# A change to a kernel

A Trainium2 kernel in Tile. Each change is traced through the code before it is run; then its result is given, and at the end why.

## The inputs

From the reference program:

~~~python
D_MODEL = 1024
BATCH = 1
SEQ = 256
DEPTH = 2
BRANCH_WIDTH = D_MODEL // 2
N_BRANCHES = 4
ATT_HEADS = 8
ATT_KV_HEADS = 2
ATT_HEAD_DIM = BRANCH_WIDTH // ATT_HEADS
ROT_DIM = ATT_HEAD_DIM // 4
ROPE_THETA = 500000.0
IDX_HEADS = 4
IDX_HEAD_DIM = 64
INDEX_TOPK = 256
Q_BLOCK = 128
RWKV_HEAD = 64
RWKV_HEADS = BRANCH_WIDTH // RWKV_HEAD
RWKV_DECAY_LORA = 32
RWKV_A_LORA = 32
RWKV_GATE_LORA = 96
RWKV_GN_EPS = 64e-5
POOL_WINDOWS = (2, 4, 8, 16)
POOL_GROUPS = len(POOL_WINDOWS)
POOL_GROUP_DIM = BRANCH_WIDTH // POOL_GROUPS
RET_HEADS = 8
RET_KEY_DIM = BRANCH_WIDTH // 2 // RET_HEADS
RET_VALUE_DIM = BRANCH_WIDTH // RET_HEADS
RET_CHUNK = 128
RET_THETA = 10000.0
RET_GN_EPS = 1e-6
D_FF = 4 * D_MODEL
NORM_EPS = 1e-5
A_COLS = (ATT_HEADS * ATT_HEAD_DIM, ATT_KV_HEADS * ATT_HEAD_DIM, ATT_KV_HEADS * ATT_HEAD_DIM,
          IDX_HEADS * IDX_HEAD_DIM, IDX_HEAD_DIM, IDX_HEADS)
C_COLS = (BRANCH_WIDTH,)
N_A = sum(A_COLS)
N_B = sum(B_COLS)
N_C = sum(C_COLS)
def setup_inputs(seed=0):
    out = dict(first_inputs(seed))
    for name, value in second_inputs(seed + 1).items():
        if name != "x":
            out[name + "_2"] = value
    return out
def setup_inputs(seed=0):
    import zlib
    import numpy as np
    out = dict(_drawn_inputs(seed))
    spreads = {}
    factors = {'rwkv_w2': 2.946,
     'rwkv_a0': 2.865,
     'rwkv_k_k': 2.706,
     'norm_mix_2': 6.007,
     'norm_ffn_2': 4.68,
     'gdn_a_log_2': 3.624,
     'gdn_o_norm_2': 8.0,
     'mla_q_norm_2': 8.0,
     'mla_kv_norm_2': 8.0,
     'final_norm_2': 2.958}
    for name, (base, spread) in spreads.items():
        noise = np.random.default_rng([zlib.crc32(name.encode()), seed]).standard_normal(out[name].shape)
        drawn = base * np.exp(spread * noise) if base else spread * noise
        out[name] = jnp.asarray(drawn.astype(out[name].dtype))
    for name, factor in factors.items():
        out[name] = (out[name] * factor).astype(out[name].dtype)
    return out
~~~

## The kernel

This version passes the check below. Parts that the changes do not touch are left out, as marked.

~~~python
import math
from contextlib import ExitStack
import numpy as np
import concourse.bacc as _bacc
import concourse.bass as bass
import concourse.tile as tile
from concourse import mybir
from concourse.bass_utils import run_bass_kernel_spmd
import concourse._compat as _compat
def _quiet(*args, **kwargs):
    pass
_compat.warn_once_per_call_stack = _quiet
# ... lines 13 to 17 left out
F = mybir.dt.float32
R = mybir.dt.float32r
# ... lines 20 to 24 left out
OP = mybir.AluOpType
AX = mybir.AxisListType
PSUM = bass.MemoryType.PSUM
P = 128
S = 256
# ... lines 30 to 37 left out
def chunks_t(w):
    k, n = w.shape
    return w.reshape(2, 4, P, n // 256, 256).transpose(3, 0, 2, 1, 4).reshape(-1, P, 4, 256)
# ... lines 41 to 52 left out
def constants():
    p = np.arange(P)
    h8 = np.arange(8)
    ident = np.eye(P)
# ... lines 57 to 97 left out
MODS = (([(0, 0, 32)], 5.0), ([(0, 32, 48), (1, 0, 8)], 6.6), ([(1, 8, 24)], 8.0), ([(1, 24, 48)], 4.0))
# ... lines 99 to 107 left out
PV2 = _lay([("nm", 8), ("nf", 8), ("mb", 48), ("gd", 2), ("cv", 48), ("on", 1), ("qn", 4), ("kn", 2)])
def pack(a):
# ... lines 110 to 117 left out
    qcols = np.concatenate([rng(A + h * 64, 64) for h in hp])
# ... lines 119 to 122 left out
    fc = np.concatenate(fc)
    tc_ = np.concatenate([qcols, rng(A + 512, 256), rng(A + 768, 256), rng(Dd, 1024)])
    o["wf"] = f(np.stack([chunks_f(w_in[l][:, fc]) for l in range(L)]))
    o["wt"] = f(np.stack([chunks_t(w_in[l][:, tc_]) for l in range(L)]))
    pvs, sms = [], []
    for l in range(L):
        mu = a["rwkv_mu"][l]
        m = lambda s, n: mu[s - B:s - B + n]
        mu1 = np.concatenate([m(gd0, 96), m(wd0, 32)])[:, None]
        mu2 = np.zeros((P, 1), np.float32)
        mu2[:32, 0] = m(ad0, 32)
        pvs.append(np.concatenate([
# ... lines 135 to 137 left out
            cols(a["ret_gn_g"][l]), cols(a["gate_b"][l].reshape(-1)), cols(a["mlp_norm_g"][l])], 1))
        sm = np.zeros((P, 1536), np.float32)
# ... lines 140 to 142 left out
        sm[:, 1024:] = a["pool_w"][l].transpose(1, 0, 2).reshape(P, 512)
        sms.append(sm)
    o["pv1"] = f(np.stack(pvs))
    o["sm1"] = f(np.stack(sms))
    wb = a["w_branch"].reshape(L, 4, W, D).copy()
    rows = np.concatenate([rng(h * 64, 64) for h in hp])
    wb[:, 0] = wb[:, 0][:, rows]
    o["wb"] = f(wb.reshape(L, 4, 4, P, 4, 2, P).transpose(0, 1, 4, 3, 5, 2, 6))
# ... lines 151 to 153 left out
    o["x"] = f(a["x"].reshape(S, D))
    o["pos"] = f(np.stack([a["positions"].reshape(S), a["positions_2"].reshape(S)]).astype(np.int32)
                 .reshape(2, 2, P).transpose(2, 0, 1))
    o["fin1"] = f(a["final_norm_g"].reshape(1, D))
    o["cst"], o["cst1"], o["msk"] = CARR, LARR, MARR
    o["c"] = f(a["c_2"].reshape(1, D))
    o["modw"] = f(a["mod_w_2"].reshape(L, D, 48, P).transpose(0, 2, 3, 1))
    hw = a["hy_w_in_2"][0]
    ba = np.zeros((D, P), np.float32)
    ba[:, 0:4] = hw[:, 2048:2052]
    ba[:, 32:36] = hw[:, 2052:2056]
    o["hyf"] = f(np.concatenate([chunks_f(ba), chunks_f(hw[:, :2048])], 0))
# ... lines 166 to 177 stand in the diff
    o["wq"] = f(np.stack([chunks_f(a["peer_w_q_2"][l]) for l in range(L)]))
    o["sk"] = f(a["peer_sub_keys_2"].reshape(L, 2, 8, P, P).transpose(0, 1, 4, 2, 3))
    o["pu"] = f(a["peer_u_2"].reshape(L, P, P, 8, P).transpose(0, 1, 4, 3, 2))
    o["pw"] = f(a["peer_v_2"].reshape(L, P, P, D))
    o["fin2"] = f(cols(a["final_norm_2"]))
    pv = []
    for l in range(L):
# ... lines 185 to 189 left out
        d["cv"] = a["gdn_conv_2"][0].reshape(4, 12, P).transpose(2, 1, 0).reshape(P, 48)
        d["on"] = cols(a["gdn_o_norm_2"][0])
        d["qn"] = cols(a["mla_q_norm_2"][0])
        d["kn"] = cols(a["mla_kv_norm_2"][0])
        pv.append(np.concatenate([d[k] for k in PV2 if k != "_n"], 1))
    o["pv2"] = f(np.stack(pv))
    return o
class Plan:
    LAG = 0.3
    def __init__(s, tc):
# ... lines 200 to 203 left out
        s.last = 0.0
        s.floor = 0.0
        s.after = {}
# ... lines 207 to 211 left out
    def alloc(s, key, bufs, ap):
# ... lines 213 to 221 left out
        q.append(name)
# ... lines 223 to 239 left out
    def cost(s, eng, op, out, ins):
        n = max([out.free_size()] + [x.free_size() for x in ins])
        if eng == "PE":
            n = out.free_size()
            if op == "matmul" and ins[-1].dtype == R:
# ... lines 245 to 278 left out
        on = [x for x in aps if x.tensor.name in s.born]
# ... lines 280 to 293 left out
                s.seen.setdefault(x.tensor.name, {})[s.box(x)] = f + (0.0 if eng == "PE" else s.LAG)
        s.last = max(s.last, f + s.LAG)
# ... lines 296 to 317 left out
        s.tensor = Noted(plan, nc.tensor, "PE")
# ... lines 319 to 322 left out
class K:
    def __init__(s, ctx, tc, I, O, upto):
        s.ctx, s.tc, s.I, s.O, s.upto = ctx, tc, I, O, upto
        s.plan = Plan(tc)
# ... lines 327 to 333 left out
    def pool(s, name, bufs=1, space=None, ctx=None):
        kw = dict(space=space) if space is not None else {}
        return (ctx or s.ctx).enter_context(s.tc.tile_pool(name=name, bufs=bufs, **kw))
    def t(s, pool, shape, dt=F, tag="t", bufs=None):
        s.n += 1
        kw = dict(bufs=bufs) if bufs is not None else {}
        y = pool.tile(shape, dt, tag=tag, name=f"{tag}_{s.n}", **kw)
        s.plan.alloc((id(pool), tag), bufs or (4 if pool in (s.pmm, s.psm) else 1), y)
        return y
    def mm(s, shape=(P, 512)):
        return s.t(s.pmm, list(shape), F, "mm")
    def sm(s, shape=(P, 512)):
        return s.t(s.psm, list(shape), F, "sm")
    def load_w(s, src, shape):
        if s.pre:
            return s.pre.pop(0)
        nc = s.nc
        n = 1
        for k in shape:
            n *= k
        raw = s.t(s.ring, [P, 1024], F, "raw", bufs=s.RAW)[:, :n]
        hi = s.t(s.ring, [P, 1024], R, "hi", bufs=s.HI)[:, :n]
        lo = s.t(s.ring, [P, 1024], R, "lo", bufs=s.HI)[:, :n]
        nc.sync.dma_start(raw, src)
        nc.scalar.copy(hi, raw)
        s.count += 1
        eng = nc.gpsimd if s.count % 4 < s.POOL4 else nc.vector
        eng.tensor_tensor(lo, raw, hi.bitcast(F), op=OP.subtract)
        v = lambda x: x.rearrange("p (a b) -> p a b", b=shape[-1]) if len(shape) == 2 else \
            x.rearrange("p (a b c) -> p a b c", b=shape[1], c=shape[2])
        return v(hi), v(lo)
    def mm3(s, out, lh, ll, rh, rl, start, stop):
        m = s.nc.tensor.matmul
        m(out, lh, rh, start=start, stop=False)
        m(out, lh, rl, start=False, stop=False)
        m(out, ll, rh, start=False, stop=stop)
    def split(s, hi, lo, src, eng=None):
        s.nc.scalar.copy(hi, src)
        s.nc.vector.tensor_tensor(lo, src, hi.bitcast(F), op=OP.subtract)
    def rsqrt(s, out, v, tmp, wide=None):
        nc = s.nc
        nc.vector.tensor_scalar(out.bitcast(I32), v.bitcast(I32), -0.5, 1597463007.0, op0=OP.mult, op1=OP.add)
        for i in range(3):
            nc.vector.scalar_tensor_tensor(tmp, out, -0.5, out, op0=OP.mult, op1=OP.mult)
            nc.vector.tensor_tensor(tmp, tmp, v, op=OP.mult)
            if i == 2 and wide is not None:
                m = wide.shape[-1]
                w = lambda x: x.to_broadcast(list(x.shape[:-1]) + [m])
                nc.vector.scalar_tensor_tensor(wide, w(tmp), 1.5, w(out), op0=OP.add, op1=OP.mult)
            else:
                nc.vector.scalar_tensor_tensor(out, tmp, 1.5, out, op0=OP.add, op1=OP.mult)
    def setup(s):
        nc, I = s.nc, s.I
        s.RAW, s.HI = 3, 3
        s.count, s.POOL4 = 0, 0
        s.pst = s.pool("pst")
# ... lines 390 to 395 left out
        s.ss = [None, None]
# ... lines 397 to 403 left out
        s.ident = s.c["ident"]
# ... lines 405 to 407 left out
        nc, I = s.nc, s.I
# ... lines 409 to 444 left out
        nc, I = s.nc, s.I
# ... lines 446 to 459 left out
    def rstd(s, t, eps):
        nc = s.nc
        v, h, y, z = (s.t(s.pst, [P, 1], F, f"rs{i}", bufs=2) for i in range(4))
        ss = s.ss[t]
# ... lines 464 to 470 left out
    def norm_T(s, pool, eps, scale, bias=None, pre=()):
        nc = s.nc
        hi = s.t(s.pst, [P, 8, S], R, "hT", bufs=1)
        lo = s.t(s.pst, [P, 8, S], R, "lT", bufs=1)
        ps = [s.mm((P, 2, S)) for k2 in range(4)]
        for t in range(2):
            rs = s.rstd(t, eps)
# ... lines 478 to 505 left out
        nc, I = s.nc, s.I
# ... lines 507 to 516 left out
    def final(s, fw, eps, out=None):
        nc = s.nc
        for t in range(2):
            rs = s.rstd(t, eps)
# ... lines 521 to 536 left out
    MARGIN = 0.2
    def run(s, gen):
        for _ in gen:
            pass
    def weave(s, *gens):
        live = [[g, 0.0, None] for g in gens]
        while live:
            best = None
            for e in live:
                if e[2] is not None and not e[2]():
                    continue
                if e[1] <= s.plan.pe + 0.05:
                    best = e
                    break
                if best is None or e[1] < best[1]:
                    best = e
            s.plan.last, s.plan.dve, best[1], best[2] = 0.0, 0.0, 0.0, None
            try:
                r = next(best[0])
            except StopIteration:
                live.remove(best)
                continue
            if r is None:
                best[1] = s.plan.last + s.MARGIN
            elif callable(r):
                best[2] = r
            else:
                best[1] = r
# ... lines 565 to 568 left out
    def layer1(s, l):
        nc, I, b1 = s.nc, s.I, s.b1
        v = s.pvs(l)
        sm = s.t(b1, [P, 1536], F, "smw", bufs=1)
        s.h = s.norm_T(b1, 1e-5, v["an"], pre=[I["wf"][l][i] for i in range(2)])
        s.plan.floor = s.plan.pe + 6
        nc.sync.dma_start(sm, I["sm1"][l])
        s.plan.floor = 0.0
        s.wf, s.wt = I["wf"][l], I["wt"][l]
        s.run(s.lora(v, sm))
        if l == 0:
            s.plan.floor = s.plan.pe
# ... lines 581 to 587 left out
            s.l = {k: late[:, o:o + n] for k, (o, n) in LOFF.items()}
            s.plan.floor = 0.0
        s.mg = s.t(b1, [P, 8, S], F, "mg", bufs=1)
        o_b = s.o_pair()
        s.done = [None] * 4
        s.merged = 0
        s.gated = []
# ... lines 595 to 601 stand in the diff
            mh = s.t(b1, [P, 4, S], R, "o4", bufs=s.O4)
            ml = s.t(b1, [P, 4, S], R, "o4", bufs=s.O4)
            for k in range(0, 4, 2):
                m2 = s.mg[:, 4 * i + k:4 * i + k + 2, :]
                nc.scalar.mul(mh[:, k:k + 2, :], m2, 0.5)
                nc.vector.scalar_tensor_tensor(ml[:, k:k + 2, :], m2, 0.5, mh[:, k:k + 2, :].bitcast(F),
                                               op0=OP.mult, op1=OP.subtract)
# ... lines 609 to 611 left out
        s.weave(s.modulate(*MODS[l]), s.mlp(l, h))
    def others(s, v, sm):
        for n, f in enumerate((lambda o: s.poolb(v, sm, o), s.dsa, lambda o: s.ret(v, o))):
# ... lines 615 to 617 left out
            yield from f(o)
            s.done[n] = o
    def f_cols(s, i, n=2):
        ps = s.mm((P, n, S))
        for j in range(n):
            yield from s.hold()
            w = s.load_w(s.wf[i + j].rearrange("p a b -> p (a b)"), (8, P))
            yield from s.proj_f(ps[:, j, :], w, s.h)
            s.held = False
        return ps
    def t_cols(s, i):
        ps = [s.mm((P, 256)) for t in range(2)]
        for half in range(2):
            yield from s.hold()
            w = s.load_w(s.wt[2 * i + half].rearrange("p a b -> p (a b)"), (4, 256))
            for t in range(2):
                sl = slice(t * P, (t + 1) * P)
                for j in range(4):
                    k = 4 * half + j
                    s.mm3(ps[t], s.h[0][:, k, sl], s.h[1][:, k, sl], w[0][:, j, :], w[1][:, j, :], k == 0, k == 7)
                    if j % 2:
                        yield 0.0
            s.held = False
        return ps
    def acc4(s):
        return [[s.sm() for n in range(2)] for t in range(2)]
    def rows_step(s, acc, items, start, stop):
        last = len(items) - 1
        for t in range(2):
            q = slice(t * P, (t + 1) * P)
            for i, (ah, al, w) in enumerate(items):
                for n in range(2):
                    c = slice(n * 512, (n + 1) * 512)
                    s.mm3(acc[t][n], ah[:, q], al[:, q], w[0][:, c], w[1][:, c], start and i == 0, stop and i == last)
    def add_acc(s, acc, g=None, pool=None):
        nc = s.nc
        for t in range(2):
            for n in (1, 0) if g is not None else (0, 1):
                c = slice(n * 512, (n + 1) * 512)
# ... lines 657 to 659 left out
                elif n:
                    y = s.t(pool, [P, 512], F, "o2", bufs=s.O2) if pool else s.y_alloc()
# ... lines 662 to 668 left out
    def rows_out(s, items, g=None, pool=None):
        acc = s.acc4()
        n = len(items)
        for i in range(0, n, 2):
            ws = []
            for ah, al, src in items[i:i + 2]:
                w = s.load_w(src, (1, 1024))
                ws.append((ah, al, (w[0][:, 0, :], w[1][:, 0, :])))
            if i < n - 2:
                for j, x in enumerate(ws):
# ... lines 679 to 682 left out
    def mlp(s, l, h):
        nc, I, b1 = s.nc, s.I, s.b1
        acc = s.acc4()
        q = []
        def down():
            j, ah, al = q.pop(0)
            ws = []
            for i in range(2):
                w = s.load_w(I["dn"][l][2 * j + i], (1, 1024))
                ws.append((ah[:, i, :], al[:, i, :], (w[0][:, 0, :], w[1][:, 0, :])))
# ... lines 693 to 698 left out
        for j in range(16):
            ps = s.mm((P, 2, S))
            for i in range(2):
                w = s.load_w(I["up"][l][2 * j + i].rearrange("p a b -> p (a b)"), (8, P))
                yield from s.proj_f(ps[:, i, :], w, h)
            r = s.t(b1, [P, 2, S], F, "gate", bufs=s.GATE)
            ah = s.t(b1, [P, 2, S], R, "o2", bufs=s.O2)
            al = s.t(b1, [P, 2, S], R, "sq", bufs=s.SQ)
# ... lines 707 to 709 left out
            q.append((j, ah, al))
            if j >= 1:
                yield from down()
        while q:
            yield from down()
        s.add_acc(acc)
    def gates(s, v):
        nc = s.nc
        for n in range(4):
            if n >= 2 and s.merged < n - 1:
                yield lambda: s.merged >= n - 1
            br = MERGE[n]
# ... lines 722 to 728 stand in the diff
                g.append(gt)
                yield 0.0
            s.gated.append(g)
    def merges(s, l):
        nc, b1 = s.nc, s.b1
        for n in range(4):
            if s.done[n] is None or len(s.gated) <= n:
                yield lambda: s.done[n] is not None and len(s.gated) > n
            oh, ol = s.done[n]
            for i, gt in enumerate(s.gated[n]):
                ps = s.mm((P, 2, S))
                yield from s.hold()
                w = s.load_w(s.I["wb"][l][MERGE[n]][i].rearrange("p a b c -> p (a b c)"), (2, 4, P))
                for j in range(2):
                    for k in range(4):
                        s.mm3(ps[:, j, :], w[0][:, j, k, :], w[1][:, j, k, :], oh[:, k, :], ol[:, k, :], k == 0, k == 3)
                        if k % 2:
                            yield 0.0
                s.held = False
                m = s.mg[:, 2 * i:2 * i + 2, :]
                if n == 0:
                    nc.vector.scalar_tensor_tensor(m, gt, 1.0, ps, op0=OP.add, op1=OP.mult)
                else:
                    nc.vector.scalar_tensor_tensor(gt, gt, 1.0, ps, op0=OP.add, op1=OP.mult)
# ... lines 753 to 758 stand in the diff
        return s.t(s.pst, [P, 2 * D], F, "x", bufs=1)
    def get_x(s):
        s.x = s.t(s.pst, [P, 2, D], F, "x", bufs=1)
        s.nc.sync.dma_start(s.x, s.xd)
    def o_pair(s):
        return (s.t(s.b1, [P, 4, S], R, "oh", bufs=s.OB), s.t(s.b1, [P, 4, S], R, "ol", bufs=s.OB))
    MIXP = 0
    ACT4, GPACE, SELP = 2, 2.0, 1
    OB, O4, O2, RA, SQ, GATE, UM = 2, 5, 4, 14, 6, 4, 1
    def o4(s, shape):
        return s.t(s.b1, [P] + list(shape), F, "o4", bufs=s.O4)
    def o2(s, shape):
        return s.t(s.b1, [P] + list(shape), F, "o2", bufs=s.O2)
    def ra(s, shape=(S,)):
        return s.t(s.b1, [P] + list(shape), F, "ra", bufs=s.RA)
    def poolb(s, v, sm, o):
# ... lines 775 to 780 left out
        for i in range(2):
            ps = yield from s.f_cols(14 + 2 * i)
# ... lines 783 to 789 left out
        for g in range(4):
            sh = 1 << (g + 1)
            nc.vector.scalar_tensor_tensor(res[:, g, 16:], y[:, g, pad + 16:], 1.0 / sh, pc[:, g, pad + 16:],
                                           op0=OP.mult, op1=OP.subtract)
            tt(res[:, g, :16], y[:, g, pad:pad + 16], p16[:, g, :], op=OP.mult)
            tt(res[:, g, :16], res[:, g, :16], pc[:, g, pad:pad + 16], op=OP.subtract)
# ... lines 796 to 800 left out
        for i in range(2):
# ... lines 802 to 805 left out
            for j in range(2):
                g = 2 * i + j
                nc.scalar.activation(oh[:, g, :], ps[:, j, :], AF.Copy, scale=v["ps"][:, g:g + 1])
                nc.vector.scalar_tensor_tensor(ol[:, g, :], ps[:, j, :], v["ps"][:, g:g + 1], oh[:, g, :].bitcast(F),
                                               op0=OP.mult, op1=OP.subtract)
            yield
    def rope(s, pool, x, t, H, half, c0):
        tt = s.nc.gpsimd.tensor_tensor
        cos = s.cos[:, t, c0:c0 + half][:, None, :].to_broadcast([P, H, half])
        sin = s.sin[:, t, c0:c0 + half][:, None, :].to_broadcast([P, H, half])
        x1 = x[:, :, :half]
        x2 = x[:, :, half:2 * half]
        u = s.t(pool, [P, 2, H * half], F, "o2", bufs=s.O2)
        w = s.t(pool, [P, 2, H * half], F, "o2", bufs=s.O2)
        r = lambda a: a.rearrange("p (h d) -> p h d", h=H)
        tt(r(u[:, 0, :]), x1, cos, op=OP.mult)
        tt(r(u[:, 1, :]), x2, cos, op=OP.mult)
        tt(r(w[:, 0, :]), x2, sin, op=OP.mult)
        tt(r(w[:, 1, :]), x1, sin, op=OP.mult)
        tt(x1, r(u[:, 0, :]), r(w[:, 0, :]), op=OP.subtract)
        tt(x2, r(u[:, 1, :]), r(w[:, 1, :]), op=OP.add)
    def dsa(s, o):
        nc, b1 = s.nc, s.b1
# ... lines 829 to 833 left out
        for i in range(4):
            pst = yield from s.t_cols(i)
# ... lines 836 to 850 left out
        for k2 in range(4):
# ... lines 852 to 859 left out
        for t in range(2):
            nk = (t + 1) * P
            q = slice(t * P, (t + 1) * P)
            acc = None
            for e in range(2):
                ps = s.sm((P, 2, S))
                rows = slice(e * 64, e * 64 + 64)
# ... lines 867 to 888 left out
            for g in range(2):
                p = s.o4((4, S))
                rows = slice(g * 64, g * 64 + 64)
                per = 512 // nk
# ... lines 893 to 905 left out
    def attend1(s, p, H, t, vs, oh, ol, alloc):
        nc = s.nc
        pT = []
        for kt in range(t + 1):
            ps = s.sm((P, H, P))
            for b in range(H):
                nc.tensor.transpose(ps[:, b, :], p[:, b, kt * P:(kt + 1) * P], s.ident)
            y = alloc((H, P))
            nc.scalar.copy(y, ps)
            pT.append(y)
            yield
        ps = s.sm((P, H, P))
        for b in range(H):
            for kt in range(t + 1):
                nc.tensor.matmul(ps[:, b, :], vs(b, kt), pT[kt][:, b, :], start=kt == 0, stop=kt == t)
        nc.scalar.copy(oh, ps)
        nc.vector.tensor_tensor(ol, ps, oh.bitcast(F), op=OP.subtract)
        yield
# ... lines 924 to 926 left out
        for kt in range(t + 1):
# ... lines 928 to 934 left out
        ps = s.sm((P, H, P))
        for kt in range(t + 1):
# ... lines 937 to 939 left out
        nc.vector.tensor_tensor(ol, ps[rows], oh.bitcast(F), op=OP.subtract)
        yield
    def softmax(s, pool, p, H, nk, scale=1.0):
        nc = s.nc
        mx = s.t(pool, [P, 8], F, "mx", bufs=2)
        sm = s.t(pool, [P, 8], F, "sx", bufs=2)
        nc.vector.tensor_reduce(mx[:, :H], p[:, :, :nk], axis=AX.X, op=OP.max)
        nc.vector.tensor_scalar(mx[:, :H], mx[:, :H], -scale, None, op0=OP.mult)
        for b in range(H):
            nc.scalar.activation(p[:, b, :nk], p[:, b, :nk], AF.Exp, bias=mx[:, b:b + 1], scale=scale,
                                 accum_out=sm[:, b:b + 1])
        nc.vector.reciprocal(sm[:, :H], sm[:, :H])
        for b in range(H):
            nc.vector.tensor_scalar(p[:, b, :nk], p[:, b, :nk], sm[:, b:b + 1], None, op0=OP.mult)
    def ret(s, v, o_out):
        nc, b1 = s.nc, s.b1
# ... lines 956 to 959 left out
        for i in range(4):
            pst = yield from s.t_cols(4 + i)
# ... lines 962 to 971 left out
        for k2 in range(2):
# ... lines 973 to 984 left out
        ps = s.sm((P, 2, 64))
# ... lines 986 to 995 left out
        for e in range(4):
            rows = slice(e * 32, e * 32 + 32)
# ... lines 998 to 1010 left out
        for i in range(2):
            ps = s.sm((P, 2, S))
            for j in range(2):
                for e in range(2):
                    h = 2 * (i + 2 * j) + e
                    for c in range(2):
# ... lines 1017 to 1019 left out
                        if c == 1:
                            rows = slice((h % 4) * 32, (h % 4) * 32 + 32)
# ... lines 1022 to 1042 left out
        ps = s.sm((P, n, S))
        for j in range(n):
            nc.tensor.matmul(ps[:, j, :], s.c["bd64"], y[:, j, :], start=True, stop=True)
        nc.vector.tensor_tensor(y, y, ps, op=OP.subtract)
# ... lines 1047 to 1049 left out
        ps = yield from s.head_rsqrt(pool, sq, 1 / 64.0, eps)
        nc.vector.tensor_tensor(y, y, ps, op=OP.mult)
    def head_rsqrt(s, pool, sq, scale, eps, floor=None):
        nc = s.nc
        n = sq.shape[1]
        ps = s.sm((P, 2, n, 2))
# ... lines 1056 to 1058 left out
        v, rs, tm = (s.t(pool, [P, 4 * n, 1], F, f"h{i}", bufs=2) for i in range(3))
        ps = ps.rearrange("p t n e -> p (t n e)")[:, :, None]
# ... lines 1061 to 1068 left out
        ps = s.sm((P, n, S))
# ... lines 1070 to 1075 left out
        nc, b1 = s.nc, s.b1
# ... lines 1077 to 1082 left out
        ps = yield from s.f_cols(0)
# ... lines 1084 to 1086 left out
        ps = s.sm((P, 2, P))
# ... lines 1088 to 1104 left out
    def rwkv_block(s, B, v, sm, o):
        nc, b1 = s.nc, s.b1
# ... lines 1107 to 1117 left out
        ps = yield from s.f_cols(i0)
        nc.scalar.copy(raw[:, 0:2, 1:], ps)
        ps = yield from s.f_cols(i0 + 2, 1)
# ... lines 1121 to 1131 left out
        ps = s.sm((P, S))
        nc.tensor.matmul(ps, sm[96:, B * P:(B + 1) * P], d1[96:, :], start=True, stop=True, tile_position=(96, 0))
        ACT(sg, ps, AF.Tanh, bias=vc("w0"), scale=0.5)
        TS(sg, sg, 0.5, 0.5, op0=OP.mult, op1=OP.add)
        ps = s.sm((P, S))
        nc.tensor.matmul(ps, sm[:32, 512 + B * P:512 + (B + 1) * P], d2, start=True, stop=True)
        ACT(a, ps, AF.Tanh, bias=vc("a0"), scale=0.5)
# ... lines 1139 to 1144 left out
        ps = yield from s.head_rsqrt(b1, sq, 1.0, 0.0, floor=1e-24)
# ... lines 1146 to 1152 left out
        ch = lambda z: z.rearrange("p (c t) -> p c t", c=2)
# ... lines 1154 to 1164 left out
        ACT(e3, x, AF.Exp, scale=-KAPPA)
        ACT(e2, x, AF.Exp, scale=KAPPA)
        ACT(e1, xm, AF.Exp, scale=-KAPPA)
        ACT(m1s, m1s, AF.Exp, scale=-KAPPA)
# ... lines 1169 to 1182 left out
        ps = s.sm((P, S))
        nc.tensor.matmul(ps, s.c["bd64"], rk[:, 0, :], start=True, stop=True)
        bonus = ra()
        STT(bonus, ps, 64.0, vv, op0=OP.mult, op1=OP.mult)
# ... lines 1187 to 1199 left out
        for u in range(4):
            c, e = divmod(u, 2)
            cc = slice(c * P, (c + 1) * P)
            rows = slice(e * 64, e * 64 + 64)
# ... lines 1204 to 1215 left out
        for c in range(2):
            cc = slice(c * P, (c + 1) * P)
            rhs = s.t(b1, [P, 2, 64], F, "rhs", bufs=4)
            for e in range(2):
                rows = slice(e * 64, e * 64 + 64)
# ... lines 1221 to 1232 left out
            if c == 0:
                ps = s.sm((P, 64))
                for e in range(2):
                    rows = slice(e * 64, e * 64 + 64)
# ... lines 1237 to 1242 left out
            for e in range(2):
                rows = slice(e * 64, e * 64 + 64)
                nc.tensor.matmul(ps[rows], Vt[:, c, rows], um[:, 2 * c + e, 3, :], start=True, stop=False)
                nc.tensor.matmul(ps[rows], U[:, e, :], um[:, 2 * c + e, 1, :], start=False, stop=c == 0)
                if c == 1:
                    nc.tensor.matmul(ps[rows], m1[rows, :], kr[rows, c, 1, :], start=False, stop=True)
            nc.scalar.copy(yt[:, 0, cc], ps)
            yield
        yield from s.head_norm(b1, yt, 64e-5, ra)
        yield 0.0
        ps = s.sm((P, S))
# ... lines 1254 to 1257 left out
        TT(y, y, ps, op=OP.mult)
        s.split(oh[:, B, :], ol[:, B, :], y)
        yield
    def tri_inverse(s, pool, nLT, box):
        nc = s.nc
        n = nLT.shape[1]
        idb = s.ident[:, None, :].to_broadcast([P, n, P])
# ... lines 1265 to 1268 left out
        for lev in range(7):
# ... lines 1270 to 1276 left out
            for u in range(n):
                if lev == 0:
                    nc.tensor.transpose(ps[:, u, :], nLT[:, u, :], s.ident)
# ... lines 1280 to 1298 left out
            yield s.plan.ready(x)
        yield s.plan.ready(xt)
        box.append(xt)
    def block2(s):
        nc, I = s.nc, s.I
        s.O4 = 3
        for l in range(2):
            with ExitStack() as ctx:
                s.b1 = b = s.pool(f"mix{l}", ctx=ctx)
                sc, sh, g = s.mod_cols(b, l, 0)
                s.h = s.norm_T(b, 1e-6, sc, sh, pre=[I["mlt"][0], I["mlt"][1]] if l else [I["hyf"][0]])
                o = (s.t(b, [P, 8, S], R, "ohh", bufs=1), s.t(b, [P, 8, S], R, "oll", bufs=1))
                if l == 0:
                    s.hybrid(o)
# ... lines 1313 to 1319 stand in the diff
            if s.upto == f"b2l{l}_mix":
                return
            with ExitStack() as ctx:
                s.peer(s.pool(f"peer{l}", ctx=ctx), l)
            if s.upto == f"b2l{l}":
# ... lines 1325 to 1330 stand in the diff
        sg = s.t(s.b1, [P, D], F, "o4", bufs=s.O4)
# ... lines 1332 to 1339 stand in the diff
                nc.sync.dma_start(raw, s.I["modw"][l][j])
                nc.vector.scalar_tensor_tensor(raw, raw, 1.0, s.cond, op0=OP.mult, op1=OP.mult,
                                               accum_out=s.mod[l][:, j:j + 1])
                yield s.plan.pe + pace
            nc.vector.tensor_tensor(s.mod[l][:, a:b], s.mod[l][:, a:b], s.pv2[l]["mb"][:, a:b], op=OP.add)
    def mod_cols(s, pool, l, half):
# ... lines 1346 to 1350 left out
    def row_of(s, row, col):
        nc = s.nc
        for i in range(2):
            ps = s.mm((P, 4, P))
            for j in range(4):
                c = col[:, 4 * i + j:4 * i + j + 1]
                nc.tensor.matmul(ps[:, j, :], c.to_broadcast([P, P]), s.ident, start=True, stop=True)
            nc.scalar.copy(row[:, i * 512:(i + 1) * 512], ps.rearrange("p j c -> p (j c)"))
        return row
    def hybrid(s, o):
        s.wf, s.wt = s.I["hyf"], s.I["hyt"]
        s.condition()
        s.weave(s.gdn(o), s.moba(o), s.modulate(*MODS[2]))
    def gdn(s, o):
        nc, b1 = s.nc, s.b1
# ... lines 1366 to 1371 left out
        ps = yield from s.f_cols(0, 1)
        ps = ps[:, 0, :]
# ... lines 1374 to 1376 left out
        r4 = slice(32, 36)
        ACT(bg[0:4], ps[0:4], AF.Tanh, scale=0.5)
# ... lines 1379 to 1381 left out
        ACT(ab[r4], ab[r4], AF.Exp, scale=-1.0)
# ... lines 1383 to 1396 left out
        for c in range(4):
            cc = slice(c * 64, (c + 1) * 64)
# ... lines 1399 to 1423 left out
        ps = s.sm((P, 2, 4))
# ... lines 1425 to 1429 left out
        def unit(x, n, scale, eps):
            ps = s.sm((P, 2, n))
            for b in range(n):
                sq = t1("sil1", (S,), 2)
                ACT(sq, x[:, b, :], AF.Square)
                for t in range(2):
                    nc.tensor.matmul(ps[:, t, b:b + 1], sq[:, t * P:(t + 1) * P], s.ones, start=True, stop=True)
                yield 0.0
            vv, rs, tm = (s.t(b1, [P, 2, 8], F, k)[:, :, :n] for k in ("g8v", "g8r", "g8t"))
            TS(vv, ps, scale, eps, op0=OP.mult, op1=OP.add)
            s.rsqrt(rs, vv, tm)
            yield
            return rs
# ... lines 1443 to 1447 left out
        rs = yield from unit(y, 8, 0.25, 1e-6)
# ... lines 1449 to 1453 left out
        of = t1("of", (4, S), 1)
        for hp in range(2):
# ... lines 1456 to 1459 left out
            for hh in range(2):
# ... lines 1461 to 1468 left out
                ch = lambda z: z.rearrange("p (c t) -> p c t", c=2)
# ... lines 1470 to 1541 left out
        rs = yield from unit(of, 4, 1 / 128.0, 1e-6)
        on = t1("onh", (1,), 1)
        TS(on, v["on"], 0.5, None, op0=OP.mult)
        for h in range(0, 4, 2):
            ps = s.sm((P, 2, S))
            spread(ps, rs, h)
# ... lines 1548 to 1552 left out
    def moba(s, o):
        nc, b1 = s.nc, s.b1
        qkv = [s.t(b1, [P, 2, 4, P], F, f"mq{i}") for i in range(3)]
        for i in range(6):
            pst = yield from s.t_cols(i)
            for t, ps in enumerate(pst):
# ... lines 1559 to 1561 left out
        for i in range(2):
            y = s.t(b1, [P, 4, S], F, f"mT{i}")
            for t in range(2):
                s.rope(b1, qkv[i][:, t], t, 4, 64, 24)
            yield
            for k2 in range(2):
                ps = s.sm((P, 2, S))
                for j in range(2):
                    for t in range(2):
                        nc.tensor.transpose(ps[:, j, t * P:(t + 1) * P], qkv[i][:, t, 2 * k2 + j, :], s.ident)
                nc.scalar.copy(y[:, 2 * k2:2 * k2 + 2, :], ps)
                yield
            T.append(y)
        qT, kT = T
        for t in range(2):
            nk = (t + 1) * P
            p = s.t(b1, [P, 4, S], F, "mp", bufs=1)
            per = 512 // nk
            for b0 in range(0, 4, per):
                ps = s.sm((P, per, nk))
                for b in range(per):
                    nc.tensor.matmul(ps[:, b, :], qT[:, b0 + b, t * P:(t + 1) * P], kT[:, b0 + b, :nk],
                                     start=True, stop=True)
                s.causal(p[:, b0:b0 + per, :nk], ps, nk, 128.0 ** -0.5)
            yield
            s.softmax(b1, p, 4, nk)
            yield
            q = slice(t * P, (t + 1) * P)
            yield from s.attend1(p, 4, t, lambda b, kt: qkv[2][:, kt, b, :], o[0][:, 4:8, q], o[1][:, 4:8, q], s.o2)
    def causal(s, p, ps, nk, scale):
        nc = s.nc
        n = p.shape[1]
        if nk > P:
            nc.scalar.mul(p[:, :, :nk - P], ps[:, :, :nk - P], scale)
        nc.vector.scalar_tensor_tensor(p[:, :, nk - P:], ps[:, :, nk - P:], scale,
                                       s.c["cbd"][:, None, :].to_broadcast([P, n, P]), op0=OP.mult, op1=OP.add)
    def mla(s, o):
# ... lines 1599 to 1610 stand in the diff
            ps = s.mm((P, 64))
            sl = slice(t * P, (t + 1) * P)
            for k in range(8):
                s.mm3(ps, s.h[0][:, k, sl], s.h[1][:, k, sl], w[0][:, k, :], w[1][:, k, :], k == 0, k == 7)
# ... lines 1615 to 1662 stand in the diff
                ps = s.mm((P, 2, S))
                for jj in range(2):
                    j = 2 * j2 + jj
                    for k in range(2):
# ... lines 1667 to 1673 stand in the diff
                ps = s.mm((P, 256))
                sl = slice(t * P, (t + 1) * P)
# ... lines 1676 to 1694 stand in the diff
                sl = slice(t * P, (t + 1) * P)
# ... lines 1696 to 1722 stand in the diff
        TS = nc.vector.tensor_scalar
        ACT = nc.scalar.activation
        sc, sh, g = s.mod_cols(pool, l, 1)
        av = s.t(pool, [P, P // 2, S, 2], F, "act")
        flat = av.rearrange("p a t j -> p (a t j)")
        ptr = [P * S]
        def arena(shape, dt=F):
# ... lines 1730 to 1741 left out
        s.b1 = pool
# ... lines 1743 to 1752 left out
        def pace():
            return s.plan.pe + PACE * s.plan.dve
        def select():
# ... lines 1756 to 1758 left out
            for b in range(0, 16, 2):
                ps = yield from s.f_cols(b)
# ... lines 1761 to 1763 left out
            for hf in range(2):
                sk = s.t(s.ring, [P, 1024], F, "raw", bufs=s.RAW)
                nc.sync.dma_start(sk, I["sk"][l][hf].rearrange("p a b -> p (a b)"))
                for t in range(2):
                    for b0 in range(0, 8, 4):
                        ps = s.sm((P, 4, P))
                        for b in range(4):
                            k = b0 + b
                            nc.tensor.matmul(ps[:, b, :], qT[:, hf * 8 + k, t * P:(t + 1) * P],
                                             sk[:, k * P:(k + 1) * P], start=True, stop=True)
                        nc.scalar.copy(sc_[:, t, hf * 8 + b0:hf * 8 + b0 + 4, :], ps)
# ... lines 1775 to 1863 left out
        def gates(half, bank):
            h64 = half * 64
            row = lambda n, m, o=0: iota[:, None, o:o + m].to_broadcast([P, n, m])
            col = lambda x, m: x[:, :, None].to_broadcast([P, x.shape[1], m])
            yield lambda: s.upped >= h64 + 64
            NB = 8
            for n in range(S // NB):
# ... lines 1871 to 1880 left out
                for m in range(NB // 4):
                    o2 = s.t(pool, [P, 4, P], B16, "o2", bufs=3)
# ... lines 1883 to 1939 left out
def body(tc, I, O, upto="all"):
# ... lines 1941 to 1951 left out
    I = {}
    for n, a in shapes.items():
        I[n] = nc.dram_tensor(n, a.shape, mybir.dt.from_np(a.dtype), kind="ExternalInput").ap()
# ... lines 1955 to 1966 left out
~~~

## The check

Each version is built for the chip and then run in the instruction-level simulator with its race detector on. The run must end, and the outputs must be finite and agree with the reference within bounds. A version can fail by a data race, a semaphore race, a deadlock, NaN or inf, wrong values, a read of memory that it has not written, or a refusal by the build. The simulator fills memory that was never written with NaN and refuses most reads of bytes that still belong to an earlier tile. Tile gives a tile its slot at its first write; tiles of one tag take their slots in the order in which the code first writes them, while other ready work may be reordered; a deadlock over slots is found when the kernel is built. The race detector takes semaphore waits and drains, with what follows from them, as order. Queue order serves between TensorE's matmuls and transposes, except in the row-tile case below; on another engine it does not order a compute instruction's write after an earlier compute instruction's read, whatever the distance. It also counts as data races, when nothing orders them, two engines on one PSUM bank and 32-partition quadrant, reads included; two matmuls from different row tiles of one tiling mode into one bank and quadrant; and two Pool instructions in which different Q7 cores both read or both write the same 16 partitions, the cores being counted from each operand's start partition. A wait on an engine's compute instruction covers its earlier compute instructions. Most reads of SBUF or PSUM bytes last written under another tensor's name are refused, padding included.

## Change 1, to the kernel above

~~~diff
--- before.py
+++ after.py
@@ -166,12 +166,12 @@
     o["hyt"] = f(chunks_t(hw[:, 2056:]))
     o["hyo"] = f(chunks_r(a["hy_w_out_2"][0]))
     mw = a["mla_w_in_2"][0]
-    o["mlt"] = f(chunks_t(mw[:, :768]))
+    o["mlt"] = f(chunks_t(np.concatenate([mw[:, 512:768], mw[:, :512]], 1)))
     o["mlk"] = f(mw[:, 768:].reshape(8, P, 64).transpose(1, 0, 2))
     uq = a["mla_w_uq_2"][0].reshape(512, 8, 192)
     uk = a["mla_w_ukv_2"][0].reshape(256, 8, 256)
     o["uqn"] = f(uq[:, :, :128].reshape(4, P, 4, 2, P).transpose(2, 1, 3, 0, 4))
-    o["uqr"] = f(uq[:, :, 128:].reshape(4, P, 2, 256).transpose(2, 1, 0, 3))
+    o["uqr"] = f(uq[:, [0, 4, 1, 5, 2, 6, 3, 7], 128:].reshape(4, P, 2, 256).transpose(2, 1, 0, 3))
     o["ukn"] = f(uk[:, :, :128].reshape(2, P, 2, 4, P).transpose(2, 1, 3, 0, 4))
     o["ukv"] = f(uk[:, :, 128:].reshape(2, P, 2, 512).transpose(2, 1, 0, 3))
     o["mlo"] = f(chunks_r(a["mla_w_out_2"][0]))
@@ -595,7 +595,6 @@
         s.room = s.put_x().rearrange("p (i j t) -> p i j t", i=4, j=2)
         s.POOL4 = s.MIXP
         s.weave(s.rwkv(v, sm, o_b), s.others(v, sm), s.merges(l), s.gates(v))
-        s.get_x()
         s.POOL4 = 0
         items = []
         for i in range(2):
@@ -722,7 +721,7 @@
             g = []
             for i in range(4):
                 ps = yield from s.f_cols(22 + n * 8 + 2 * i)
-                gt = s.room[:, i] if n % 2 else s.t(s.b1, [P, 2, S], F, "gate", bufs=s.GATE)
+                gt = s.room[:, i] if n % 2 == 0 else s.t(s.b1, [P, 2, S], F, "gate", bufs=s.GATE)
                 for j in range(2):
                     b = br * 8 + 2 * i + j
                     nc.scalar.activation(gt[:, j, :], ps[:, j, :], AF.Tanh, bias=v["gb"][:, b:b + 1], scale=0.5)
@@ -753,6 +752,8 @@
                     nc.gpsimd.tensor_tensor(m, m, gt, op=OP.add)
                 yield 0.0
             s.merged = n + 1
+            if n == 2:
+                s.get_x()
     def put_x(s):
         s.nc.sync.dma_start(s.xd, s.x)
         s.x = None
@@ -1313,7 +1314,9 @@
                     src = I["hyo"]
                 else:
                     s.condition()
-                    s.weave(s.mla(o), s.modulate(*MODS[3]))
+                    s.latent = None
+                    s.weave(*[s.mla_heads(o, t, g) for g in range(2) for t in range(2)], s.mla(o),
+                            s.modulate(*MODS[3]))
                     src = I["mlo"]
                 gr = s.row_of(s.t(b, [P, D], F, "o4", bufs=s.O4), g)
                 s.rows_out([(o[0][:, k, :], o[1][:, k, :], src[k]) for k in range(8)], gr, b)
@@ -1325,6 +1328,7 @@
                 return
     def condition(s):
         nc = s.nc
+        floor, s.plan.floor = s.plan.floor, max(s.plan.floor, s.plan.pe + 6)
         s.cond = s.t(s.b1, [P, D], F, "cond")
         src = s.I["c"]
         nc.sync.dma_start(s.cond, bass.AP(tensor=src.tensor, offset=src.offset, ap=[[0, P], [1, D]]))
@@ -1332,8 +1336,10 @@
         nc.scalar.activation(sg, s.cond, AF.Tanh, scale=0.5)
         nc.vector.tensor_scalar(sg, sg, 0.5, 0.5, op0=OP.mult, op1=OP.add)
         nc.vector.tensor_tensor(s.cond, s.cond, sg, op=OP.mult)
+        s.plan.floor = floor
     def modulate(s, parts, pace):
         nc = s.nc
+        yield s.plan.pe + 10
         for l, a, b in parts:
             for j in range(a, b):
                 raw = s.t(s.b1, [P, D], F, "o4", bufs=s.O4)
@@ -1599,12 +1605,36 @@
         nc, I, b1 = s.nc, s.I, s.b1
         v = s.pv2[1]
         s.wt = I["mlt"]
+        def unit(x, n):
+            ss = s.t(b1, [P, 2], F, "ss", bufs=2)
+            tmp = s.t(b1, [P, 2], F, "rt", bufs=2)
+            rs = s.t(b1, [P, 2], F, "rs", bufs=2)
+            for t in range(2):
+                junk = s.t(b1, [P, 512], F, "o2", bufs=s.O2)
+                nc.scalar.activation(junk[:, :n * P], x[:, t, :], AF.Square, accum_out=ss[:, t:t + 1])
+            nc.vector.tensor_scalar(ss, ss, 1.0 / (n * P), 1e-6, op0=OP.mult, op1=OP.add)
+            s.rsqrt(rs, ss, tmp)
+            for t in range(2):
+                nc.vector.tensor_scalar(x[:, t, :], x[:, t, :], rs[:, t:t + 1], None, op0=OP.mult)
+        def over(hi, lo, x, col, k2):
+            ps = s.sm((P, 2, S))
+            for j in range(2):
+                for t in range(2):
+                    k = 2 * k2 + j
+                    nc.tensor.transpose(ps[:, j, t * P:(t + 1) * P], x[:, t, k * P:(k + 1) * P], s.ident)
+            for j in range(2):
+                k = 2 * k2 + j
+                c = v[col][:, k:k + 1]
+                nc.scalar.activation(hi[:, k, :], ps[:, j, :], AF.Copy, scale=c)
+                nc.vector.scalar_tensor_tensor(lo[:, k, :], ps[:, j, :], c, hi[:, k, :].bitcast(F),
+                                               op0=OP.mult, op1=OP.subtract)
         cq = s.t(b1, [P, 2, 512], F, "cq")
         ck = s.t(b1, [P, 2, 256], F, "ck")
-        for i in range(3):
-            pst = yield from s.t_cols(i)
-            for t, ps in enumerate(pst):
-                nc.scalar.copy(cq[:, t, i * 256:(i + 1) * 256] if i < 2 else ck[:, t, :], ps)
+        pst = yield from s.t_cols(0)
+        for t, ps in enumerate(pst):
+            nc.scalar.copy(ck[:, t, :], ps)
+        unit(ck, 2)
+        kready = s.plan.last + s.MARGIN
         kr = s.t(b1, [P, 2, 2, 64], F, "kr")
         w = s.load_w(I["mlk"].rearrange("p a b -> p (a b)"), (8, 64))
         for t in range(2):
@@ -1615,48 +1645,26 @@
             nc.scalar.copy(kr[:, t, 0, :], ps)
             s.rope(b1, kr[:, t, 0:1, :], t, 1, 32, 88)
             nc.gpsimd.tensor_copy(kr[:, t, 1, :], kr[:, t, 0, :])
+        for i in range(2):
+            pst = yield from s.t_cols(1 + i)
+            for t, ps in enumerate(pst):
+                nc.scalar.copy(cq[:, t, i * 256:(i + 1) * 256], ps)
+        unit(cq, 4)
+        qready = s.plan.last + s.MARGIN
+        yield kready
+        kh, kl = (s.t(b1, [P, 2, S], R, n) for n in ("chk", "clk"))
+        over(kh, kl, ck, "kn", 0)
+        krT = s.t(b1, [P, S], F, "krT")
         ps = s.sm((P, S))
         for t in range(2):
             nc.tensor.transpose(ps[:, t * P:(t + 1) * P], kr[:, t].rearrange("p a b -> p (a b)"), s.ident)
-        krT = s.t(b1, [P, S], F, "krT")
         nc.scalar.copy(krT, ps)
-        cT = []
-        for name, x, n, col in (("q", cq, 4, "qn"), ("k", ck, 2, "kn")):
-            ss = s.t(b1, [P, 2], F, "ss", bufs=2)
-            tmp = s.t(b1, [P, 2], F, "rt", bufs=2)
-            rs = s.t(b1, [P, 2], F, "rs", bufs=2)
-            for t in range(2):
-                junk = s.t(b1, [P, 512], F, "o2", bufs=s.O2)
-                nc.scalar.activation(junk[:, :n * P], x[:, t, :], AF.Square, accum_out=ss[:, t:t + 1])
-            nc.vector.tensor_scalar(ss, ss, 1.0 / (n * P), 1e-6, op0=OP.mult, op1=OP.add)
-            s.rsqrt(rs, ss, tmp)
-            for t in range(2):
-                nc.vector.tensor_scalar(x[:, t, :], x[:, t, :], rs[:, t:t + 1], None, op0=OP.mult)
-            hi = s.t(b1, [P, n, S], R, f"ch{name}")
-            lo = s.t(b1, [P, n, S], R, f"cl{name}")
-            for k2 in range(n // 2):
-                ps = s.sm((P, 2, S))
-                for j in range(2):
-                    for t in range(2):
-                        k = 2 * k2 + j
-                        nc.tensor.transpose(ps[:, j, t * P:(t + 1) * P], x[:, t, k * P:(k + 1) * P], s.ident)
-                for j in range(2):
-                    k = 2 * k2 + j
-                    c = v[col][:, k:k + 1]
-                    nc.scalar.activation(hi[:, k, :], ps[:, j, :], AF.Copy, scale=c)
-                    nc.vector.scalar_tensor_tensor(lo[:, k, :], ps[:, j, :], c, hi[:, k, :].bitcast(F),
-                                                   op0=OP.mult, op1=OP.subtract)
-            cT.append((hi, lo))
-        (qh, ql), (kh, kl) = cT
-        qn = s.t(b1, [P, 8, S], F, "qnT")
+        qh, ql = (s.t(b1, [P, 4, S], R, n) for n in ("chq", "clq"))
+        yield qready
+        for k2 in range(2):
+            over(qh, ql, cq, "qn", k2)
+        yield 0.0
         kn = s.t(b1, [P, 8, S], F, "knT")
-        for i in range(4):
-            w = s.load_w(I["uqn"][i].rearrange("p a b c -> p (a b c)"), (2, 4, P))
-            ps = s.mm((P, 2, S))
-            for j in range(2):
-                for k in range(4):
-                    s.mm3(ps[:, j, :], w[0][:, j, k, :], w[1][:, j, k, :], qh[:, k, :], ql[:, k, :], k == 0, k == 3)
-            nc.scalar.copy(qn[:, 2 * i:2 * i + 2, :], ps)
         for i in range(2):
             w = s.load_w(I["ukn"][i].rearrange("p a b c -> p (a b c)"), (4, 2, P))
             for j2 in range(2):
@@ -1667,7 +1675,11 @@
                         s.mm3(ps[:, jj, :], w[0][:, j, k, :], w[1][:, j, k, :], kh[:, k, :], kl[:, k, :],
                               k == 0, k == 1)
                 nc.scalar.copy(kn[:, 4 * i + 2 * j2:4 * i + 2 * j2 + 2, :], ps)
+                yield 0.0
         qr = s.t(b1, [P, 2, 8, 64], F, "qr")
+        qrT = s.t(b1, [P, 4, S], F, "qrT")
+        qn = s.t(b1, [P, 8, S], F, "qnT")
+        val = s.t(b1, [P, 2, 8, P], F, "val")
         for i in range(2):
             w = s.load_w(I["uqr"][i].rearrange("p a b -> p (a b)"), (4, 256))
             for t in range(2):
@@ -1676,19 +1688,19 @@
                 for k in range(4):
                     s.mm3(ps, qh[:, k, sl], ql[:, k, sl], w[0][:, k, :], w[1][:, k, :], k == 0, k == 3)
                 nc.scalar.copy(qr[:, t, 4 * i:4 * i + 4, :].rearrange("p h d -> p (h d)"), ps)
-        for t in range(2):
-            s.rope(b1, qr[:, t], t, 8, 32, 88)
-        qrT = s.t(b1, [P, 4, S], F, "qrT")
-        for k2 in range(2):
-            ps = s.sm((P, 2, S))
-            for j in range(2):
-                for t in range(2):
-                    k = 2 * k2 + j
-                    nc.tensor.transpose(ps[:, j, t * P:(t + 1) * P],
-                                        qr[:, t, 2 * k:2 * k + 2, :].rearrange("p h d -> p (h d)"), s.ident)
-            nc.scalar.copy(qrT[:, 2 * k2:2 * k2 + 2, :], ps)
-        val = s.t(b1, [P, 2, 8, P], F, "val")
+                s.rope(b1, qr[:, t, 4 * i:4 * i + 4, :], t, 4, 32, 88)
+                yield 0.0
+        rready = s.plan.last + s.MARGIN
         for i in range(2):
+            for i2 in range(2 * i, 2 * i + 2):
+                w = s.load_w(I["uqn"][i2].rearrange("p a b c -> p (a b c)"), (2, 4, P))
+                ps = s.mm((P, 2, S))
+                for j in range(2):
+                    for k in range(4):
+                        s.mm3(ps[:, j, :], w[0][:, j, k, :], w[1][:, j, k, :], qh[:, k, :], ql[:, k, :],
+                              k == 0, k == 3)
+                nc.scalar.copy(qn[:, 2 * i2:2 * i2 + 2, :], ps)
+                yield 0.0
             w = s.load_w(I["ukv"][i].rearrange("p a b -> p (a b)"), (2, 512))
             for t in range(2):
                 ps = s.mm()
@@ -1696,27 +1708,39 @@
                 for k in range(2):
                     s.mm3(ps, kh[:, k, sl], kl[:, k, sl], w[0][:, k, :], w[1][:, k, :], k == 0, k == 1)
                 nc.scalar.copy(val[:, t, 4 * i:4 * i + 4, :].rearrange("p h d -> p (h d)"), ps)
-        scale = 192.0 ** -0.5
-        def heads(t, e):
-            nk = (t + 1) * P
-            q = slice(t * P, (t + 1) * P)
-            p = s.t(b1, [P, 4, S], F, "mp", bufs=2)
-            per = 512 // nk
-            rows = slice(e * 64, e * 64 + 64)
-            for b0 in range(0, 4, per):
-                ps = s.sm((P, per, nk))
-                for b in range(per):
-                    h = 2 * (b0 + b) + e
-                    nc.tensor.matmul(ps[:, b, :], qn[:, h, q], kn[:, h, :nk], start=True, stop=False)
-                    nc.tensor.matmul(ps[:, b, :], qrT[rows, h // 2, q], krT[rows, :nk], start=False, stop=True)
-                s.causal(p[:, b0:b0 + per, :nk], ps, nk, scale)
-            yield
-            s.softmax(b1, p, 4, nk)
-            yield
-            yield from s.attend1(p, 4, t, lambda b, kt: val[:, kt, 2 * b + e, :], o[0][:, e:e + 7:2, q],
-                                 o[1][:, e:e + 7:2, q], s.o2)
-        s.weave(heads(0, 0), heads(0, 1))
-        s.weave(heads(1, 0), heads(1, 1))
+                yield 0.0
+            for k2 in range(0 if i else 2):
+                yield rready
+                ps = s.sm((P, 2, S))
+                for j in range(2):
+                    for t in range(2):
+                        k = 2 * k2 + j
+                        nc.tensor.transpose(ps[:, j, t * P:(t + 1) * P],
+                                            qr[:, t, 2 * k:2 * k + 2, :].rearrange("p h d -> p (h d)"), s.ident)
+                nc.scalar.copy(qrT[:, 2 * k2:2 * k2 + 2, :], ps)
+            s.latent = qn, qrT, kn, krT, val, i + 1
+            yield 0.0
+    def mla_heads(s, o, t, g):
+        nc, b1 = s.nc, s.b1
+        yield lambda: s.latent and s.latent[5] > g
+        qn, qrT, kn, krT, val, _ = s.latent
+        nk = (t + 1) * P
+        q = slice(t * P, (t + 1) * P)
+        p = s.t(b1, [P, 4, S], F, "mp", bufs=4)
+        per = 512 // nk
+        rows = slice(g * 64, g * 64 + 64)
+        for b0 in range(0, 4, per):
+            ps = s.sm((P, per, nk))
+            for b in range(per):
+                h = 4 * g + b0 + b
+                nc.tensor.matmul(ps[:, b, :], qn[:, h, q], kn[:, h, :nk], start=True, stop=False)
+                nc.tensor.matmul(ps[:, b, :], qrT[rows, b0 + b, q], krT[rows, :nk], start=False, stop=True)
+            s.causal(p[:, b0:b0 + per, :nk], ps, nk, 192.0 ** -0.5)
+            yield 0.0
+        s.softmax(b1, p, 4, nk)
+        yield
+        h = slice(4 * g, 4 * g + 4)
+        yield from s.attend1(p, 4, t, lambda b, kt: val[:, kt, 4 * g + b, :], o[0][:, h, q], o[1][:, h, q], s.o2)
     def peer(s, pool, l):
         nc, I = s.nc, s.I
         TT = nc.vector.tensor_tensor
~~~

### Trace

1. Hunks in order.
- `pack`: `mlt` columns become k latent first, then q. `uqr` heads are reordered to [0,4,1,5,2,6,3,7].
- `layer1`: `s.get_x()` after the weave is removed.
- `gates`: `s.room` (tag "x", pool `pst`, bufs=1) serves even n, and tag "gate" (bufs 4) serves odd n.
- `merges`: `s.get_x()` is issued after n == 2.
- `block2`: four `mla_heads` generators are woven with `mla` and `modulate`, gated by `s.latent`.
- `condition` and `modulate`: plan floor and a first yield of a time.
- `mla`: new helpers `unit` and `over`. Reordered use of "mm", "sm", ring tags "raw/hi/lo", "o2", "ss/rt/rs", with new yields.
- `mla_heads`: tag "mp" goes from bufs 2 to 4, heads 4g..4g+3, `rows` chosen by g.

2. `mlt`. `chunks_t` of 768 columns gives chunk index 2·block+half, which is what `t_cols(i)` reads as `s.wt[2*i+half]`. Block 0 is now `mw[:, 512:768]` and goes to `ck`. Blocks 1 and 2 go to `cq[:, t, 0:256]` and `[256:512]`. `pre=[I["mlt"][0], I["mlt"][1]]` is popped by the first two `load_w` calls. Does anything load earlier? The heads yield a callable first, and `modulate` uses `dma_start` directly. `t_cols(0)` therefore takes both, holding k columns.

3. `uqr`. After the reorder, position p holds head [0,4,1,5,2,6,3,7][p]. The flat 512 columns split into two chunks of 256, so chunk i lands in `qr[:, t, 4i:4i+4]` at positions 4i..4i+3. Transpose k takes positions 2k and 2k+1, so `qrT[0:64, k]` is head k and `qrT[64:128, k]` is head k+4. `qrT[rows, b0+b]` with `rows = g*64..` is head 4g+b0+b, equal to `h`. `krT` holds the rope key twice through `tensor_copy(kr[:, t, 1, :], kr[:, t, 0, :])`, so both halves serve. `qn`, `kn` and `val` keep natural order: `val[:, kt, 4g+b]` and `o[0][:, 4g:4g+4, q]` match `src[k]` in `rows_out`. The rope on four heads reshapes `u` of shape [P,2,128] with h=4, half 32, and that fits.

4. Who writes before the heads read? `s.latent[5] > g` releases g=0 after trip i=0. By then `kn` is complete (written before the loop), `qn[0:4]` comes from i2=0,1, and `val[:, :, 0:4]` is written. `range(0 if i else 2)` is `range(2)` at i=0, so all four `qrT` columns are written. g=1 is released after trip i=1, which writes `qn[4:8]` and `val[4:8]`. `s.latent and ...` returns None while unset, so the generator is skipped. `mla` never yields a callable in the printed lines, so `best` stays defined. The body of `hold` is left out. Every read follows its write in program order.

5. Slot "x", bufs=1. The order is old x, then `room` (first written by gate n=0), then new x. Gate n=0 writes wait for the release of old x, whose last reader is the DMA `dma_start(s.xd, s.x)`, issued before the weave. Gate n=2 waits on `s.merged >= 1`, so merge 0 has issued its reads of `room[:, i]`, and Tile tracks the write-after-read on that tile. Merge 2 does `gt = (gt+1)*ps` and the gpsimd add on `room`, then `get_x`. Is `room` touched later? n=3 is odd and uses "gate", so it is not. The new x DMA waits for release of `room` by merge 2, which needs only loads traced before it. Later sync-queue loads are not its inputs, so no cycle forms. It reads `s.xd` after the store, and the chain store, release, room writes, release, load orders the two.

6. Tag "gate", 4 slots. n=1 takes all four. n=3 starts after `s.merged >= 2`, when merge 1 has issued its reads. n=1 has no wait, so it needs the four slots free at the start. In the old order n=0 took them; now n=1 takes them slightly later. Whether other code uses "gate" or `s.x` during the weave lies in lines left out. In the printed lines only `mlp` uses "gate", after the weave.

7. "mm" and the ring in `mla`. `t_cols(0)` fills two "mm" tiles, and both are copied. The `mlk` weight pair is consumed with no yield between load and matmuls. New yields come while `w` is held in the `ukn`, `uqr` and `ukv` loops. Can another generator take a ring slot then? `mla_heads` and `modulate` call no `load_w`, so the 3-slot ring is used by `mla` alone. Each `ps` is copied out before its yield.

8. "sm", 4 slots. In `mla_heads` each `ps` is written by its matmuls and read by `causal` before `yield 0.0`. At t=0, per=4 and the shape is (P,4,128). At t=1, per=2 and the shape is (P,2,256), two trips. Both are 2 KiB, one bank. The groups are closed in sequence (`start=True`, then `stop=True`) before the next b starts. The Trainium skill, PSUM, states that a first matmul clears bits and not data, so earlier columns survive. The transposes in `mla` and `attend1` also finish a tile between yields.

9. Row tiles. The Trainium skill, PSUM, warns that different row tiles of one tiling mode must not write one bank at once. One score tile receives a full 128-row matmul and a 64-row matmul at row g·64. Within a tile g is fixed, so only one 64-row tile writes it. g=0 and g=1 use separate live PSUM tiles. A reused slot waits on its release by the `causal` readers, a semaphore wait.

10. "o2", 4 slots, held across yields in `attend1`. Generators A(t0,g0) and C(t0,g1) hold one `y` each, and B(t1,g0) and D(t1,g1) hold two each, six in all. Can four be held while a fifth is needed? A deadlock needs the fifth tile's slot to be freed only by work queued behind it. `weave` takes the first entry with time ≤ pe+0.05, otherwise the earliest. A and B are released at i=0. C and D are released after two `uqn` chunks and one `ukv` chunk more. A bad order would be B1, D1, A1, C1, B2, or similar. A and C free their slots on the next step, which depends on nothing later. The Python order could still put B2's copy ahead of A's matmuls, but those matmuls need only a free "sm" slot and A's `y`. B2's blocked tile holds one "sm" slot of four. A then likely completes and frees a slot. With B and D at two each, both can finish. The exact interleave depends on `Plan` lines left out. The ropes and `junk` use "o2" before any head starts.

11. Small tags. `mx/sx` (bufs 2) live inside one `softmax` call with no yield. `ss/rt/rs` see two `unit` calls for two slots. "mp" has four tiles for four slots. In `over`, `kh` of shape [P,2,S] is written at k=0,1 from normalised `ck`, and `qh` at k=0..3.

12. Space. "mp" grows from 2×4 KiB to 4×4 KiB, 8 KiB more per partition in pool `mix1`. The printed tags there add up to about 100 KiB: o 16, o4 12, o2 8, cond 4, cq/ck 6, ch/cl 12, qn/kn/val 24, qr/qrT 8, mp 16, kr/krT 2. `pst` and the ring (36 KiB) come on top. The full total cannot be formed from the printed lines.

13. Weighing. The indices, the `uqr` permutation and the write-before-read order all agree. The riskiest new access is the early `get_x` into the single "x" slot. It is closed by `gt = s.room[:, i] if n % 2 == 0`, which leaves `room` unused after merge 2. Two possible faults remain. One is a slot cycle on "o2" or "sm" among four heads, and the other is 8 KiB too much SBUF. Neither is certain from the printed lines. The forecast is a pass.

Verdict before the run: it passes the check (chance of passing: 66 in 100).

### Result

The version passed the check.

## Why change 1 passed

A near version failed with a data race:

~~~text
PsumBankConflict: PSUM bank conflict (core 0): PE WRITE(sm_4454_26911) and the earlier PE WRITE(sm_4454_26911) both use PSUM bank 5, partitions 0-31, and nothing orders them: the earlier instruction is PE instruction #17600 and engine PE is only synchronized with PE instructions through #17598. PSUM collision: two Tensor Engine matmuls from different row tiles (stationary operands at SBUF partitions 0 and 64, tiling mode 64x128) write the same PSUM bank quadrant (partitions 0-127 and 0-127) without ordering. The PE array runs different row tiles of one tiling mode concurrently; on trn2 this is NRT error 1004 (PSUM_COLLISION) at 4 or more fp32 columns per matmul and silently wrong sums at 1-2 [cut]
~~~

From that version to this one:

~~~diff
--- before.py
+++ after.py
@@ -172,5 +172,5 @@
     uk = a["mla_w_ukv_2"][0].reshape(256, 8, 256)
     o["uqn"] = f(uq[:, :, :128].reshape(4, P, 4, 2, P).transpose(2, 1, 3, 0, 4))
-    o["uqr"] = f(uq[:, :, 128:].reshape(4, P, 2, 256).transpose(2, 1, 0, 3))
+    o["uqr"] = f(uq[:, [0, 4, 1, 5, 2, 6, 3, 7], 128:].reshape(4, P, 2, 256).transpose(2, 1, 0, 3))
     o["ukn"] = f(uk[:, :, :128].reshape(2, P, 2, 4, P).transpose(2, 1, 3, 0, 4))
     o["ukv"] = f(uk[:, :, 128:].reshape(2, P, 2, 512).transpose(2, 1, 0, 3))
@@ -1710,13 +1710,13 @@
                 nc.scalar.copy(val[:, t, 4 * i:4 * i + 4, :].rearrange("p h d -> p (h d)"), ps)
                 yield 0.0
-            if i == 0:
+            for k2 in range(0 if i else 2):
                 yield rready
-            ps = s.sm((P, 2, S))
-            for j in range(2):
-                for t in range(2):
-                    k = 2 * i + j
-                    nc.tensor.transpose(ps[:, j, t * P:(t + 1) * P],
-                                        qr[:, t, 2 * k:2 * k + 2, :].rearrange("p h d -> p (h d)"), s.ident)
-            nc.scalar.copy(qrT[:, 2 * i:2 * i + 2, :], ps)
+                ps = s.sm((P, 2, S))
+                for j in range(2):
+                    for t in range(2):
+                        k = 2 * k2 + j
+                        nc.tensor.transpose(ps[:, j, t * P:(t + 1) * P],
+                                            qr[:, t, 2 * k:2 * k + 2, :].rearrange("p h d -> p (h d)"), s.ident)
+                nc.scalar.copy(qrT[:, 2 * k2:2 * k2 + 2, :], ps)
             s.latent = qn, qrT, kn, krT, val, i + 1
             yield 0.0
@@ -1729,11 +1729,11 @@
         p = s.t(b1, [P, 4, S], F, "mp", bufs=4)
         per = 512 // nk
+        rows = slice(g * 64, g * 64 + 64)
         for b0 in range(0, 4, per):
             ps = s.sm((P, per, nk))
             for b in range(per):
                 h = 4 * g + b0 + b
-                rows = slice(h % 2 * 64, h % 2 * 64 + 64)
                 nc.tensor.matmul(ps[:, b, :], qn[:, h, q], kn[:, h, :nk], start=True, stop=False)
-                nc.tensor.matmul(ps[:, b, :], qrT[rows, h // 2, q], krT[rows, :nk], start=False, stop=True)
+                nc.tensor.matmul(ps[:, b, :], qrT[rows, b0 + b, q], krT[rows, :nk], start=False, stop=True)
             s.causal(p[:, b0:b0 + per, :nk], ps, nk, 192.0 ** -0.5)
             yield 0.0
~~~

The change was most exposed in the score tile of `mla_heads`. There one "sm" tile receives a 128-row matmul and a 64-row rope matmul for each head. The deciding rule is in the check and in the Trainium skill, PSUM: matmuls from different row tiles of one tiling mode must not write one bank and quadrant at once, and TensorE queue order does not separate them. The message agrees.

In the near version, `rows = slice(h % 2 * 64, h % 2 * 64 + 64)` alternated between partitions 0 and 64, because `h = 4 * g + b0 + b` runs over consecutive heads within one `ps`. The message names stationary operands at partitions 0 and 64, mode 64x128, on one tile. The earlier of the two writes is PE instruction #17600, while #17598 is only the last instruction that PE is synchronized with. The diff alters no other 64-row matmul, so the two are rope matmuls of an even and an odd head.

This version sets `rows = slice(g * 64, g * 64 + 64)` outside the loop, so each tile sees only one 64-row tile beside the 128-row matmuls. The original was protected by fixing `e` per generator. The permutation `[0, 4, 1, 5, 2, 6, 3, 7]` puts head k on rows 0 to 63 and head k+4 on rows 64 to 127 of `qrT[:, k]`. `range(0 if i else 2)` then writes all four `qrT` columns before g=0 reads them. The pass settles nothing about the chip.

The trace in hindsight. Step 9 decided it: "Within a tile g is fixed, so only one 64-row tile writes it." Steps 3 and 4 closed the permutation and the write order of `qrT`.

Step 12 rounds low in "add up to about 100 KiB": its own items give 16+12+8+4+6+12+24+8+16+2 = 108 KiB.

Step 10 rested on `Plan` lines left out and on assumed reordering. Step 6 rested on left-out uses of "gate" and `s.x`. Step 4 rested on the unseen body of `hold`.

The pass settles both open doubts for this build: no slot cycle on "o2" or "sm", and the 8 KiB growth of "mp" fits.

To carry over. When heads are regrouped so that several share one PSUM tile, check that 64-row matmuls of one tiling mode that write the same bank and quadrant of that tile, with nothing ordering them, take their operands from the same start partition. Check also that the host-side weight permutation and the transposes supply those rows before the first read.
